# A change to a kernel

A Trainium2 kernel in raw Bass. Each change is traced through the code before it is run; then its result is given, and at the end why.

## The inputs

From the reference program:

~~~python
D_MODEL = 2048
BATCH = 1
SEQ = 256
DEPTH = 1
DEC_BATCH = 8
DEC_SEQ = 1
PAST_LEN = 2048
PAGE_SIZE = 128
S5_WIDTH = D_MODEL // 2
S5_GROUP = 16
S5_GROUPS = S5_WIDTH // S5_GROUP
S5_STATE = 64
HG_WIDTH = D_MODEL // 2
HG_HEAD_DIM = 128
HG_HEADS = HG_WIDTH // HG_HEAD_DIM
HG_CHUNK = 64
SPLIT_SIZES = (S5_WIDTH, HG_WIDTH, HG_WIDTH, HG_WIDTH, HG_WIDTH, D_MODEL, D_MODEL)
IN_COLS = sum(SPLIT_SIZES)
SPLIT_POINTS = tuple(np.cumsum(SPLIT_SIZES)[:-1].tolist())
N_GROUPS = 4
EXPERTS_PER_GROUP = 8
N_EXPERTS = N_GROUPS * EXPERTS_PER_GROUP
TOP_K = 2
D_EXPERT = 256
PLE_DIM = 256
DEEPNORM_ALPHA = (2 * DEPTH) ** 0.25
DEEPNORM_BETA = (8 * DEPTH) ** -0.25
LN_EPS = 1e-5
RMS_EPS = 1e-6
DT_MIN = 1e-3
DT_MAX = 1e-1
kernel_name = "s5_hgrn2_gated_parallel_hiermoe_decoder_step"
F32 = jnp.float32
~~~

The reference program's inputs, by name, type and shape:

~~~text
x_prompt: float32 [1, 256, 2048]
x_sample: float32 [8, 1, 2048]
p_prompt: float32 [1, 1, 256, 256]
p_sample: float32 [1, 8, 1, 256]
state_s5_re: float32 [1, 8, 64, 64]
state_s5_im: float32 [1, 8, 64, 64]
state_hgrn: float32 [1, 8, 8, 128, 128]
w_in: float32 [1, 2048, 9216]
s5_lambda_re: float32 [1, 64, 64]
s5_lambda_im: float32 [1, 64, 64]
s5_log_dt: float32 [1, 64]
s5_b_re: float32 [1, 64, 64, 16]
s5_b_im: float32 [1, 64, 64, 16]
s5_c_re: float32 [1, 64, 16, 64]
s5_c_im: float32 [1, 64, 16, 64]
s5_d: float32 [1, 1024]
s5_w_glu: float32 [1, 1024, 1024]
hg_lower_bounds: float32 [1, 1024]
hg_norm_gain: float32 [1, 128]
w_branch_a: float32 [1, 1024, 2048]
w_branch_b: float32 [1, 1024, 2048]
w_out: float32 [1, 2048, 2048]
ln1_gain: float32 [1, 2048]
ln1_bias: float32 [1, 2048]
w_group_router: float32 [1, 2048, 4]
b_group_router: float32 [1, 4]
w_expert_router: float32 [1, 2048, 32]
b_expert_router: float32 [1, 32]
w_exp_gate: float32 [1, 32, 2048, 256]
w_exp_up: float32 [1, 32, 2048, 256]
w_exp_down: float32 [1, 32, 256, 2048]
w_ple_proj: float32 [1, 256, 2048]
w_ple_gate: float32 [1, 2048, 2048]
ln2_gain: float32 [1, 2048]
ln2_bias: float32 [1, 2048]
~~~

## The kernel

This version passes the check below. Parts that the changes do not touch are left out, as marked.

~~~python
from contextlib import ExitStack
import numpy as np
import concourse.bass as bass
from concourse import mybir
F32 = mybir.dt.float32
F32R = mybir.dt.float32r
I32 = mybir.dt.int32
U32 = mybir.dt.uint32
ALU = mybir.AluOpType
ACT = mybir.ActivationFunctionType
AX_X = mybir.AxisListType.X
P = 128
D = 2048
KD = D // P
T = 256
NB = 8
NT = T + NB
HALF = 128
W = 1024
KW = W // P
NST = 32
# ... lines 22 to 70 left out
def build(nc, t, outs):
# ... lines 72 to 76 left out
    ZSZ = KW * NT * 4
# ... lines 78 to 80 left out
    R_AR = R_HI + RH * 8192
    assert R_AR + 59776 <= end
    used_const = [R_CONST]
    def at(name, off, shape, dt=F32):
        return nc.alloc_sbuf_tensor_at(name, shape, dt, offset=off)
    def const(name, shape, dt=F32):
        size = 4
        for s in shape[1:]:
            size *= s
        off = used_const[0]
        used_const[0] = off + (size + 31) // 32 * 32
        assert used_const[0] <= R_XT, name
        return at(name, off, shape, dt)
    ident = const("ident", [P, 128])
    lowtri = const("lowtri", [P, 128])
    iota = const("iota", [P, 128])
    ones = const("ones", [P, 128])
    small = const("small", [P, 16])
    maskJ, maskC, maskB, maskQ = small[:, 0:4], small[:, 4:6], small[:, 6:8], small[:, 8:16]
    router_at = used_const[0]
# ... lines 101 to 111 stand in the diff
    xs = const("xs", [P, 2, 256])
    fin_at = used_const[0]
# ... lines 114 to 119 stand in the diff
    mv = const("mv", [P, 3, 2])
    rstd = const("rstd", [P, 3])
    nmr = const("nmr", [P, 3])
    XT = at("XT", R_XT, [P, KD, NT])
    U = at("U", R_Z, [P, KW, NT])
    Q = at("Q", R_Z + ZSZ, [P, KW, NT])
    FG = at("FG", R_Z + 2 * ZSZ, [P, KW, NT])
    IV = at("IV", R_Z + 3 * ZSZ, [P, KW, NT])
    G = at("G", R_Z + 4 * ZSZ, [P, KW, NT])
    GA = at("GA", R_GAB, [P, KD, NT])
    GB = at("GB", R_GAB + KD * NT * 4, [P, KD, NT])
    XH = at("XH", R_GAB, [P, KD, NT], F32R)
    XL = at("XL", R_GAB + KD * NT * 4, [P, KD, NT], F32R)
    raw = at("raw", R_RAW, [P, RD, 2048])
    lo = at("lo", R_RAW, [P, RD, 2048], F32R)
    hi = at("hi", R_HI, [P, RH, 2048], F32R)
    xtok = at("xtok", R_AR, [P, 3, D])
    Pr = at("Pr", R_AR, [P, NST, HALF])
# ... lines 138 to 147 stand in the diff
    o = R_Z + 4 * ZSZ
    yblk = at("yblk", o, [P, 2, NST, 32])
    o = R_Z + ZSZ
    ptmp = at("ptmp", o, [P, NST, 64])
    o = R_Z + 2 * ZSZ
    ptmp2 = at("ptmp2", o, [P, NST, 64])
    bbz = at("bbz", o, [P, 2, NST, 16])
    btmp = at("btmp", o + 4096, [P, NST, 16])
# ... lines 156 to 161 left out
    ublk = at("ublk", o + 5664, [P, KW, 4, NB])
    st1 = at("st1", o + 6688, [P, 256])
    st2 = at("st2", o + 7712, [P, 256])
    assert o + 8736 <= R_AR + 59392
    PP = at("PP", R_AR, [P, HG, T])
    SS = at("SS", R_AR + 4096, [P, HG, T])
    kt = at("kt", R_AR + 8192, [P, 2, HG, T])
    qt = at("qt", R_AR + 16384, [P, 2, HG, T])
# ... lines 170 to 183 left out
    YGH = at("YGH", R_AR, [P, KW, NT], F32R)
    YGL = at("YGL", R_AR + 51328, [P, KW, NT], F32R)
    YAH = at("YAH", R_AR + 2 * ZSZ, [P, KW, NT], F32R)
    YAL = at("YAL", R_AR + 3 * ZSZ, [P, KW, NT], F32R)
    YBH = at("YBH", R_AR + 4 * ZSZ, [P, KW, NT], F32R)
    YBL = at("YBL", R_AR + 5 * ZSZ, [P, KW, NT], F32R)
# ... lines 190 to 197 left out
    plebuf = at("plebuf", sigtmp_at, [P, 4, NT])
# ... lines 199 to 202 left out
    assert R_AR + 52384 + 8192 <= end
# ... lines 204 to 211 left out
    gsil = at("gsil", masks_at, [P, FE])
    hid = at("hid", masks_at + 1024, [P, FE])
    hidT = at("hidT", masks_at + 2048, [P, 2, 128])
    combg = at("combg", masks_at + 3072, [P, 2])
# ... lines 216 to 226 left out
    diag = at("diag", sigtmp_at, [P, 2, NT])
    spread_ln = at("spread_ln", R_AR + 16384, [P, 2, NT])
    small_at = [router_at]
    def router_small(name, shape, dt=F32):
# ... lines 231 to 235 left out
        assert small_at[0] <= router_at + 2048, name
# ... lines 237 to 262 left out
    ln1 = const("ln1", [P, 2, KD])
    lnk = const("lnk", [P, 2, KD])
    warm = const("warm", [P, 1])
    oh = const("oh", [P, 3, GROUPS])
    mem = const("mem", [P, 3, NEXP])
    comb = const("comb", [P, 3, NEXP])
    rank = const("rank", [P, 3, NEXP])
    flagf = const("flagf", [P, 2])
    flag = const("flag", [P, 1], I32)
    order = const("order", [P, NEXP], I32)
    with ExitStack() as ctx:
        def sem(name):
            return ctx.enter_context(nc.semaphore(name))
        bank = [ctx.enter_context(nc.psum_tensor(f"bank{n}", [P, 512], F32)) for n in range(8)]
# ... lines 277 to 286 left out
        acc_read = [sem(f"bank{m}_read") for m in range(4)]
# ... lines 288 to 299 left out
        bu_ready, bu_read = sem("bu_ready"), sem("bu_read")
        xt_ready, xt_used = sem("s5_x_ready"), sem("s5_x_used")
        fin_read = sem("s5_last_columns_read")
# ... lines 303 to 338 left out
            if n < N_BB:
                return view(t["s5_w_glu"], (n - N_GLU) % 2, (n - N_GLU) // 2, 4, 512)
            if n < N_BA:
                return view(t["w_branch_b"], (n - N_BB) % 2, (n - N_BB) // 2, 4, 512)
            if n < N_O:
                return view(t["w_branch_a"], (n - N_BA) % 2, (n - N_BA) // 2, 4, 512)
            return view(t["w_out"], (n - N_O) % 4, (n - N_O) // 4, 4, 512)
        def ahead_of(n):
# ... lines 347 to 353 stand in the diff
        fin_at = {}
        for i in range(NST // 2):
            fin_at.setdefault(min(int(s5_time(2 * i + 1) + 1.5), S5_END), []).append(i)
        s5_pe = {}
        for i in range(NST // 2):
            events = [(s5_time(2 * i) - 0.5, "in", i)]
            if i < NST // 2 - 1:
                events.append((s5_time(2 * i + 2) + 0.25, "out", i))
            for when, what, pair in events:
                s5_pe.setdefault(int(4 * when + 1e-6), []).append((when, what, pair))
# ... lines 364 to 439 left out
        def _(pe):
            ring = [4, 5, 6, 7]
            def side(name):
                b = ring[0]
                ring.append(ring.pop(0))
# ... lines 445 to 448 left out
                return bank[b]
            def stored(name):
                side_read(pe, name)
            def mm(out, w, x, start, stop):
                return nc.tensor.matmul(out, w, x, start=start, stop=stop)
# ... lines 454 to 466 left out
            def dense_chunk(n, blk, nk, kq, last_kq, xh, xl, xraw, slot, hslot, ahead=None):
                for m in range(4):
                    if ahead is not None:
# ... lines 470 to 472 left out
                    for k in range(nk):
                        cols = slice(k * 512 + m * 128, k * 512 + (m + 1) * 128)
                        first, stop = kq == 0 and k == 0, last_kq and k == nk - 1
                        kx = kq * nk + k
                        if xh is None:
                            ins = mm(bank[m][:, 0:NT], raw[:, slot, cols], xraw[:, kx], first, stop)
                        else:
                            ins = mm3(bank[m][:, 0:NT], hi[:, hslot, cols], lo[:, slot, cols],
                                      xh[:, kx], xl[:, kx], first, stop)
                    if last_kq and m < 3:
                        ins.then_inc(acc_ready, 1)
# ... lines 484 to 495 stand in the diff
            ybank = {}
            def s5_out(i):
                k, pair = divmod(i, 2)
                if pair == 0:
                    ybank[k] = side(("y", k))
                pe.wait_ge(xt_ready, 2 * i + 2)
                for ri in range(2):
                    for j in (2 * pair, 2 * pair + 1):
                        last = mm(ybank[k][32 * j:32 * j + 32, 0:T], CT[:, ri, k, 32 * j:32 * j + 32],
                                  xpair[i % 2][:, j % 2, ri, :], ri == 0, ri == 1)
                        if ri == 1:
                            last.then_inc(xt_used, 1)
                for ri in range(2):
                    for j in (2 * pair, 2 * pair + 1):
                        xv = xs[:, ri, :].rearrange("p (b t) -> p b t", b=NB)[:, :, 4 * k + j]
                        last = mm(ybank[k][32 * j:32 * j + 32, T:NT], CT[:, ri, k, 32 * j:32 * j + 32], xv,
                                  ri == 0, ri == 1)
                if pair == 1:
# ... lines 514 to 517 left out
            def hgrn(hg, p):
                H0 = hg * HG
                what, hh = p if isinstance(p, tuple) else (p, None)
                if p == 0:
                    if hg:
                        ring[:] = [6, 7]
# ... lines 524 to 532 left out
                    for name, src, h0 in (("sv", IV, H0), ("sk", kk, 0)):
                        b = side((name, hg))
                        for hh in range(HG):
                            last = nc.tensor.transpose(b[0:NB, hh * 128:(hh + 1) * 128],
                                                       src[:, h0 + hh, T:NT], ident[:, :])
                        last.then_inc(misc_ready, 1)
                if p in range(8):
                    if p:
                        pe.wait_ge(h_q, 7 * hg + p)
                    else:
                        pe.wait_ge(bu_read, NST)
                    for hp in range(2):
# ... lines 545 to 547 left out
                        for q in range(4):
                            hh, c = 2 * hp + q // 2, q % 2
                            cs = slice(c * 128, (c + 1) * 128)
                            kl = kk[:, hh, cs] if p <= 1 else kt[:, p % 2, hh, cs]
                            ql = Q[:, H0 + hh, cs] if p == 0 else qt[:, p % 2, hh, cs]
                            last = mm(bank[4 + n % 2][:, q * 128:(q + 1) * 128], kl, ql, True, True)
# ... lines 554 to 572 left out
                if what == "outer":
                    if hh == 0:
                        stored(("sk", hg))
                        pe.wait_ge(h_scread, 16 * hg + 16)
                        ring.extend([4, 5])
# ... lines 578 to 583 left out
                if what == "sample":
# ... lines 585 to 591 left out
                    for s in range(NB):
                        rows = slice(32 * (s % 4), 32 * (s % 4) + 32)
                        last = mm(b[rows, s // 4 * 128:(s // 4 + 1) * 128], Q[:, H0 + hh, T + s - 31:T + s + 1],
# ... lines 595 to 617 left out
            for c in range(N_GLU):
# ... lines 619 to 643 left out
                if c == 9:
# ... lines 645 to 648 left out
                        stored((5, ri, 1))
                    stored((5, 0, 0))
                    for ri in range(2):
                        for k in range(KW):
                            last = mm(b[:, ri * 256 + k * 32:ri * 256 + (k + 1) * 32], BBT[:, ri, k, :],
                                      ublk[:, k].rearrange("p j b -> p (j b)"), True, True)
                    last.then_inc(misc_ready, 1)
                    for ri in range(2):
# ... lines 657 to 664 stand in the diff
                    pe.wait_ge(bu_read, NST)
                    ring[:] = [6, 7]
                    pe.wait_ge(yt_ready, KW)
                    b = side("fin")
                    pe.wait_ge(fin_read, NST // 2)
                    for ri in range(2):
                        last = nc.tensor.transpose(b[0:NST, ri * 128:(ri + 1) * 128], fin[:, ri, :],
                                                   ident[:, :])
# ... lines 673 to 692 left out
            def dense(n0, n1, blk0, kqs, xh, xl, after=None, parts=(0, 0)):
                for n in range(n0, n1):
# ... lines 695 to 699 left out
                    if after is not None and kq == 1 and blk > blk0:
                        after(blk - blk0 - 1)
                if after is not None:
                    after((n1 - n0) // kqs - 1)
            ring[:] = [6, 7, 4, 5]
# ... lines 705 to 709 left out
            ring.remove(7)
# ... lines 711 to 722 left out
            def raw_logits(j):
# ... lines 724 to 728 left out
                for J in range(4 * j, 4 * j + 4):
                    last = mm(bank[7][0:36, 0:NT], wrr[:, J], XT[:, J], J == 0, J == KD - 1)
# ... lines 731 to 751 left out
            def keep_clock(n):
                for i in range(n):
                    mm(bank[0][:, 0:NT], MH[:, i % 4, 0:128], MH[:, i % 4, :], True, True)
            def fixed_counts():
                b = side("fixed")
                pe.wait_ge(oh_ready, 2)
                for tt, (t0, tn) in enumerate(TOK):
                    cs = slice(tt * FIXED, (tt + 1) * FIXED)
# ... lines 760 to 765 left out
            def counts():
                b = side("rank")
                pe.wait_ge(oh_ready, 3)
                for tt, (t0, tn) in enumerate(TOK):
                    cs = slice(tt * NEXP, (tt + 1) * NEXP)
# ... lines 771 to 785 left out
            def ple_gate(cb, kq):
# ... lines 787 to 790 left out
                for m in range(4):
                    if kq == 0:
                        banks_free(m)
                    for k in range(4):
                        last = mm(bank[m][:, 0:NT], mslot[c % RM][:, k * 512 + m * 128:k * 512 + (m + 1) * 128],
# ... lines 796 to 799 left out
            def ple_projection(cb):
                c = m_at["pp", cb]
                m_landed(pe, c)
                for m in range(4):
                    pe.wait_ge(ple_sig, 4 * cb + m + 1)
                    for k in range(2):
                        last = mm(bank[m][:, 0:NT], mslot[c % RM][:, k * 512 + m * 128:k * 512 + (m + 1) * 128],
# ... lines 807 to 832 left out
            def slots(rnd, g):
                ne = len(PLANS[rnd][g])
                blk, half, _ = block_of(rnd, g)
                cols, buf = slice(half * 128, (half + 1) * 128), blk % 2
# ... lines 837 to 878 left out
            def gate_up(rnd, g, between):
# ... lines 880 to 889 left out
                for s in range(4):
# ... lines 891 to 898 left out
                    for k in range(4):
                        kx = 4 * s + k
                        for i in range(ne):
                            rows = slice(width * i, width * (i + 1))
                            x = place_in_block * 128 + width * i
                            w = mslot[slot[i] % RM].rearrange("p (i k f) -> p k i f", k=4, i=2)
                            last = mm(bank[4][rows, :].rearrange("p (i f) -> p i f", i=2),
# ... lines 906 to 909 left out
            def down(rnd, g, after=None):
# ... lines 911 to 913 left out
                for h, (n0, n1) in enumerate(pieces(rnd, g)):
                    if after is not None and h:
# ... lines 916 to 920 left out
                    for nb in range(n0, n1):
                        banks_free(nb)
                        for j in range(2):
                            for i in range(ne):
                                rows = slice(width * i, width * (i + 1))
                                at_ = (j * (n1 - n0) + nb - n0) * 512
                                last = mm(bank[nb][rows, :], hidT[:, j, rows],
# ... lines 928 to 998 left out
        def _(sp):
            cc = t["consts"]
            def small_inputs():
                with nc.allow_non_contiguous_dma(reason="three short vectors, a feature on each partition"):
                    sp.dma_start(dskip[:, :], t["s5_d"][0].rearrange("(k p) -> p k", p=P)).then_inc(s_vec, 16)
                    sp.dma_start(lbraw[:, :], t["hg_lower_bounds"][0].rearrange("(k p) -> p k", p=P)).then_inc(
                        s_vec, 16)
                    sp.dma_start(gnorm[:, :], t["hg_norm_gain"][0].rearrange("(k p) -> p k", p=P)).then_inc(s_vec, 16)
# ... lines 1007 to 1110 left out
        def _(pool):
            def state_view(x, h):
                return x[0, :, h].rearrange("b k v -> k b v")
            for k in range(KD):
                side_read(pool, ("x", k))
                nc.gpsimd.tensor_tensor(XL[:, k, :], XT[:, k, :], XH[:, k, :].bitcast(F32),
                                        ALU.subtract).then_inc(xt_done, 1)
            pool.wait_ge(trig_done, 3)
            for n, w in enumerate(LEVELS[:-1]):
                cr = Pr[:, :, w - 1:w].to_broadcast([P, NST, w])
                ci = Pi[:, :, w - 1:w].to_broadcast([P, NST, w])
                for i, (dst, x, y, op) in enumerate(((Pr, cr, ci, ALU.subtract), (Pi, ci, cr, ALU.add))):
                    tmp = ptmp[:, :, 0:w]
                    new = dst[:, :, w:2 * w]
                    nc.gpsimd.tensor_tensor(tmp, Pr[:, :, 0:w], x, ALU.mult).then_inc(tab_part, 1)
                    nc.gpsimd.tensor_tensor(new, Pi[:, :, 0:w], y, ALU.mult).then_inc(tab_part, 1)
# ... lines 1127 to 1129 left out
            pool.wait_ge(xt_used, NST)
# ... lines 1131 to 1140 left out
            pool.wait_ge(xt_used, NST)
# ... lines 1142 to 1186 left out
        def _(act):
# ... lines 1188 to 1206 left out
            def hgrn(hg, p):
# ... lines 1208 to 1227 left out
                if what == "sample":
                    b, read = side(("o", hg, hh))
                    nc.scalar.activation(O4[:, hh, 0:T], b[:, 0:T], ACT.Copy)
                    nc.scalar.activation(sq[:, hh, 0:T], b[:, 0:T], ACT.Square).then_inc(read, 1)
                    b, read = side(("os", hg, hh))
                    nc.scalar.activation(osam[:, hh % 2, :], b[:, 0:256], ACT.Copy).then_inc(read, 1)
                if what == "turn":
# ... lines 1235 to 1237 left out
                    nc.scalar.activation(sq[:, hh, T:NT], of_sample, ACT.Square).then_inc(read, 1)
# ... lines 1239 to 1244 left out
            for c in range(N_GLU):
# ... lines 1246 to 1248 left out
                if c == 1:
# ... lines 1250 to 1253 left out
                    nc.scalar.activation(lbraw[:, :], lbraw[:, :], ACT.Exp).then_inc(lb_exp, 1)
                if c == 2:
                    act.wait_ge(ang_ready, 2)
                    nc.scalar.activation(Pi[:, :, 0], par[:, 4], ACT.Sin).then_inc(trig_done, 1)
                    nc.scalar.activation(Pr[:, :, 0], par[:, 5], ACT.Sin).then_inc(trig_done, 1)
# ... lines 1259 to 1269 left out
                for i in fin_at.get(c, []):
                    act.wait_ge(xt_ready, 2 * i + 2)
                    nc.scalar.activation(fin[:, :, 2 * i:2 * i + 2],
                                         xpair[i % 2][:, :, :, T - 1].rearrange("p t r -> p r t"),
                                         ACT.Copy).then_inc(fin_read, 1)
                if c == S5_END + 1:
                    act.wait_ge(yt_ready, KW)
# ... lines 1277 to 1301 left out
            for n in range(N_GLU, N_END):
# ... lines 1303 to 1310 left out
                if n < N_BB and n % 2 == 1:
                    blk, b0 = (n - N_GLU) // 2, BLK_GLU
                    for m in range(4):
# ... lines 1314 to 1316 left out
                        nc.scalar.activation(sigtmp[:, k % 2, :], bank[m][:, 0:NT], ACT.Sigmoid).then_inc(
# ... lines 1318 to 1334 left out
                if n == N_END - 1:
                    to_htok(3)
                    act.wait_ge(logT_done, 1)
                    nc.scalar.activation(logT[:, :], bank[7][0:36, 0:NT], ACT.Copy).then_inc(logT_read, 1)
# ... lines 1339 to 1350 left out
            for half in range(2):
                ks = slice(8 * half, 8 * half + 8)
# ... lines 1353 to 1366 left out
            def ple_sigmoid(cb):
                if cb:
                    act.wait_ge(misc_ready, misc["ple", cb - 1, 2][0] + 1)
                for m in range(4):
# ... lines 1371 to 1374 left out
                    nc.scalar.activation(plebuf[:, m, :], bank[m][:, 0:NT], ACT.Sigmoid).then_inc(ple_sig, 1)
            def slots(rnd, g):
# ... lines 1377 to 1381 left out
                for i in range(ne):
                    rows = slice(width * i, width * (i + 1))
                    last = nc.scalar.activation(combg[rows, g % 2:g % 2 + 1], b[rows, i:i + 1], ACT.Copy)
                last.then_inc(read, 1)
            def gather(rnd, blk, u):
                b, read = side(("ga", rnd, blk, u))
                n = 128 * len(BLOCKS[rnd][blk])
                for k in range(2 * u, 2 * u + 2):
                    cs = slice(k % 2 * 256, k % 2 * 256 + n)
# ... lines 1391 to 1393 left out
            def store(rnd, g):
                for nb in range(4):
# ... lines 1396 to 1402 left out
                    nc.scalar.activation(outh[:, nb % 2, :], bank[nb][:, :], ACT.Copy).then_inc(out_high, 1)
            def silu(rnd, g):
                gate_up_done(act, rnd, g)
                nc.scalar.activation(gsil[:, :], bank[4][:, 0:FE], ACT.Silu).then_inc(silu_done, 1)
# ... lines 1407 to 1410 left out
            def expert_round(rnd):
# ... lines 1412 to 1416 left out
                for g in range(groups):
                    nxt = next_block(rnd, g)
                    early = 6 if nxt is not None else 0
# ... lines 1420 to 1434 left out
                    for u in range(early, 8 if nxt is not None else early):
# ... lines 1436 to 1462 left out
        def _(dve):
# ... lines 1464 to 1466 left out
            def link(ins):
                count[0] += 1
                ins.then_inc(chain, 1)
            def settle():
                dve.wait_ge(chain, count[0])
            def side(name):
                n, b, use = misc[name]
                dve.wait_ge(misc_ready, n + 1)
                return bank[b], misc_read[b]
            def low(n):
                s = split_count(n)
                dve.wait_ge(hi_done, s + 1)
                v.tensor_tensor(lo[:, n % RD, :], raw[:, n % RD, :], hi[:, s % RH, :].bitcast(F32),
                                ALU.subtract).then_inc(lo_done, 1)
# ... lines 1481 to 1487 left out
            def lower_bounds():
                dve.wait_ge(lb_exp, 1)
                link(v.reciprocal(oml[:, :], lbraw[:, :]))
                settle()
                link(v.tensor_tensor(oml[:, :], oml[:, :], lbraw[:, :], ALU.mult))
                settle()
                link(v.tensor_tensor(lb[:, :], oml[:, :], oml[:, :], ALU.subtract))
                settle()
                link(v.tensor_scalar(oml[:, :], lb[:, :], -1.0, 1.0, ALU.mult, ALU.add))
                settle()
            def params_1():
# ... lines 1499 to 1508 left out
                link(v.tensor_scalar(par[:, 6], par[:, 6], magic, None, ALU.subtract))
# ... lines 1510 to 1516 left out
            def params_2():
# ... lines 1518 to 1521 left out
                link(v.tensor_copy(mag[:, :], par[:, 3]))
                link(v.tensor_tensor(ab[:, 0], par[:, 3], Pr[:, :, 0], ALU.mult))
                link(v.tensor_tensor(ab[:, 1], par[:, 3], Pi[:, :, 0], ALU.mult))
# ... lines 1525 to 1538 left out
                link(v.tensor_tensor(par[:, 12], par[:, 12], par[:, 13], ALU.subtract))
# ... lines 1540 to 1543 left out
            def input_matrix():
                zr = par[:, 10].unsqueeze(2).to_broadcast([P, NST, 16])
                zi = par[:, 12].unsqueeze(2).to_broadcast([P, NST, 16])
                dve.wait_ge(s_bc, 16 * 6)
                for ri, (x, y, op) in enumerate(((0, 1, ALU.subtract), (1, 0, ALU.add))):
# ... lines 1549 to 1566 left out
            def last_powers(i, steps):
# ... lines 1568 to 1570 left out
                cr = Pr[:, :, w - 1:w].to_broadcast([P, NST, w])
                ci = Pi[:, :, w - 1:w].to_broadcast([P, NST, w])
                dst, x, y, op = ((Pr, cr, ci, ALU.subtract), (Pi, ci, cr, ALU.add))[i]
                new = dst[:, :, w:2 * w]
                if 0 in steps:
                    link(v.tensor_tensor(ptmp2[:, :, :], Pr[:, :, 0:w], x, ALU.mult))
                if 1 in steps:
                    link(v.tensor_tensor(new, Pi[:, :, 0:w], y, ALU.mult))
# ... lines 1579 to 1582 left out
            def spread_u():
                for m in range(4):
                    dve.wait_ge(acc_read[m], 2)
                for j in range(4):
                    last = v.tensor_tensor(ublk[:, :, j, :], U[:, :, T:NT],
                                           maskJ[:, j:j + 1].unsqueeze(2).to_broadcast([P, KW, NB]), ALU.mult)
                last.then_inc(ublk_ready, 1)
            def sample_states():
# ... lines 1591 to 1594 left out
                ar = ab[:, 0].unsqueeze(1).to_broadcast([P, NB, NST])
                ai = ab[:, 1].unsqueeze(1).to_broadcast([P, NB, NST])
                for ri, (x, y, op) in enumerate(((ar, ai, ALU.subtract), (ai, ar, ALU.add))):
                    link(v.tensor_tensor(bt(st1[:, :]), bt(sT[:, 0]), x, ALU.mult))
                    link(v.tensor_tensor(bt(st2[:, :]), bt(sT[:, 1]), y, ALU.mult))
                    settle()
                    link(v.tensor_tensor(st1[:, :], st1[:, :], st2[:, :], op))
                    settle()
                    link(v.tensor_tensor(xs[:, ri].rearrange("p (b t) -> p t b", b=NB),
                                         st1[:, :].rearrange("p (b t) -> p t b", b=NB),
                                         b[:, ri * 256:(ri + 1) * 256].rearrange("p (t b) -> p t b", b=NB),
                                         ALU.add))
# ... lines 1607 to 1648 stand in the diff
                b, read = side(("y", k))
                v.scalar_tensor_tensor(out=U[:, k, :], in0=U[:, k, :], scalar=dskip[:, k:k + 1],
                                       in1=b[:, 0:NT], op0=ALU.mult, op1=ALU.add).then_inc(read, 1)
                if k == KW - 1:
                    side_read(dve, ("y", k - 1))
                    side_read(dve, ("y", k))
                    settle()
                    v.memset(told, 0.0).then_inc(yt_ready, KW)
            def level(hg, i):
# ... lines 1658 to 1660 left out
                qv = Q[:, H0:H0 + HG, 0:T]
                kv = kk[:, :, 0:T]
# ... lines 1663 to 1671 left out
                else:
                    for h in range(HG):
                        link(v.tensor_tensor(
                            qt[:, i % 2, h].rearrange("p (b u w) -> p b u w", u=2, w=w)[:, :, 1, :],
                            Q[:, H0 + h, 0:T].rearrange("p (b u w) -> p b u w", u=2, w=w)[:, :, 1, :],
# ... lines 1677 to 1679 left out
                    else:
                        for h in range(HG):
                            last = v.tensor_tensor(
                                kt[:, i % 2, h].rearrange("p (b u w) -> p b u w", u=2, w=w)[:, :, 0, :],
                                kk[:, h, 0:T].rearrange("p (b u w) -> p b u w", u=2, w=w)[:, :, 0, :],
# ... lines 1685 to 1691 left out
                nb_ = HG * T // (2 * w)
# ... lines 1693 to 1698 left out
            def scores(hg, i):
                for hp in range(2):
# ... lines 1701 to 1706 left out
                    v.copy_predicated(
                        Sc[:, 2 * hp:2 * hp + 2].rearrange("p h c t -> p (h c) t"),
                        masks[:, i, :].bitcast(U32).unsqueeze(1).to_broadcast([P, 4, 128]),
                        bank[4 + n % 2][:, :].rearrange("p (q t) -> p q t", q=4)).then_inc(h_scread, 1)
            def spread(hg, hh):
# ... lines 1712 to 1715 left out
                v.tensor_tensor(svblk[:, :, :],
                                svq[:, hh * 128:(hh + 1) * 128].bitcast(F32).unsqueeze(1).to_broadcast([P, NB, 128]),
                                maskQ.unsqueeze(2).to_broadcast([P, NB, 128]),
                                ALU.mult).then_inc(h_blk, 1)
            def sample_lows(hg):
                for n, (name, dst, quads) in enumerate((("sv", svq, (32, 96)), ("sk", skq, (64, 96)))):
                    b, read = side((name, hg))
                    dve.wait_ge(h_kvh, 4 * hg + 2 * n + 2)
                    for r0 in quads:
                        last = v.tensor_tensor(dst[r0:r0 + NB, :], b[0:NB, :], dst[0:NB, :].bitcast(F32),
                                               ALU.subtract)
# ... lines 1727 to 1730 left out
            def hgrn(hg, p):
                H0 = hg * HG
                what, hh = p if isinstance(p, tuple) else (p, None)
                if p == 0:
                    for m in range(4):
                        dve.wait_ge(acc_read[m], 6)
                    if hg == 0:
                        lower_bounds()
                        dve.wait_ge(xt_used, NST)
                    for h in range(H0, H0 + HG):
                        link(v.tensor_scalar(FG[:, h, :], FG[:, h, :], oml[:, h:h + 1], lb[:, h:h + 1],
# ... lines 1742 to 1749 left out
                    link(v.tensor_copy(PP[:, :, :], FG[:, H0:H0 + HG, 0:T]))
# ... lines 1751 to 1755 left out
                if p in range(1, 8):
                    if p < 7:
                        level(hg, p + 1)
                    else:
                        dve.wait_ge(h_sc, 16 * hg + 14)
                        v.tensor_tensor(kt[:, 0], kk[:, :, 0:T], SS[:, :, :], ALU.mult).then_inc(h_kts, 1)
                        link(v.tensor_tensor(qt[:, 0], Q[:, H0:H0 + HG, 0:T], PP[:, :, :], ALU.mult))
# ... lines 1763 to 1766 left out
                if p == 9:
# ... lines 1768 to 1770 left out
                    for h in range(HG):
                        last = v.scalar_tensor_tensor(out=Sf[:, h, :], in0=S0[:, h, :],
                                                      scalar=PP[:, h, T - 1:T], in1=b[:, h * 128:(h + 1) * 128],
# ... lines 1774 to 1779 left out
                if what == "outer":
                    h = H0 + hh
                    dve.wait_ge(h_stq[h % 2], 16 * (h // 2 + 1))
                    for half in range(2):
                        b, read = side(("ou", hg, hh, half))
                        for s in range(4):
                            bs = half * 4 + s
                            last = v.scalar_tensor_tensor(out=stS[:, h % 2, bs, :], in0=stS[:, h % 2, bs, :],
                                                          scalar=FG[:, h, T + bs:T + bs + 1],
# ... lines 1789 to 1805 left out
                if p == "norm":
                    for m in range(4):
                        dve.wait_ge(acc_read[m], 10)
                    for hh in range(HG):
                        b, read = side(("rb", hg, hh))
                        h = H0 + hh
                        v.scalar_tensor_tensor(out=O4[:, hh, :], in0=O4[:, hh, :], scalar=gnorm[:, 0:1],
# ... lines 1813 to 1818 left out
            for c in range(N_GLU):
                if c + 1 < 4 * SPLIT_IN:
                    low(c + 1)
                if c == 0:
                    dve.wait_ge(dt_exp, 1)
                    v.tensor_copy(parnat[:, 2, :].rearrange("t (g n) -> t g n", g=2),
                                  dtn[:, :].unsqueeze(2).to_broadcast([NST, 2, 64])).then_inc(dt_wide, 1)
                if c == 1:
                    params_1()
                    dve.wait_ge(s_vec, 48)
                    v.tensor_tensor(lbraw[:, :], lbraw[:, :], lbraw[:, :], ALU.subtract).then_inc(lb_diff, 1)
# ... lines 1830 to 1845 left out
                for tau in s5_at.get(c, []):
                    s5(tau)
                    if tau % 4 == 1 and tau > 4:
                        s5_y(tau // 4 - 1)
                if c == S5_END:
                    s5_y(KW - 1)
# ... lines 1852 to 1859 left out
                for hg, p in hg_at.get(c, []):
                    hgrn(hg, p)
                    if (hg, p) == (1, ("turn", 3)):
                        for i in range(2):
                            js = slice(4 * i, 4 * i + 4)
                            dve.wait_ge(a_hi, 1 + i)
                            v.tensor_tensor(YGL[:, js, :], U[:, js, :], YGH[:, js, :].bitcast(F32),
                                            ALU.subtract).then_inc(a_lo, 1)
# ... lines 1868 to 1870 left out
            v.tensor_tensor(YBL[:, :, :], G[:, :, :], YBH[:, :, :].bitcast(F32), ALU.subtract).then_inc(a_lo, 1)
            def groups_of_tokens():
# ... lines 1873 to 1894 left out
                v.tensor_tensor(gex[:, :, :], logit[:, :, 0:4], gmx[:, :, 0:1].to_broadcast([P, 3, 4]),
                                ALU.subtract).then_inc(gm_neg, 1)
# ... lines 1897 to 1899 left out
                last = v.tensor_tensor(oh[:, :, :], iota[:, 0:4].unsqueeze(1).to_broadcast([P, 3, 4]),
# ... lines 1901 to 1903 left out
            def experts_of_tokens():
                link(v.tensor_tensor(inall[:, :, :].rearrange("p t (g e) -> p t g e", g=GROUPS),
                                     logit[:, :, 4:36].rearrange("p t (g e) -> p t g e", g=GROUPS),
                                     oh[:, :, :].unsqueeze(3).to_broadcast([P, 3, GROUPS, EPG]), ALU.mult))
# ... lines 1908 to 1916 left out
                v.tensor_tensor(rsm[:, :, 0], emx[:, :, 1], emx[:, :, 0], ALU.subtract).then_inc(e_diff, 1)
# ... lines 1918 to 2050 left out
            for n in range(N_GLU, N_END):
                for ahead in ahead_of(n):
                    low(ahead)
                if N_GLU < n <= N_BB and n % 2 == 0:
# ... lines 2055 to 2057 left out
                    v.tensor_tensor(YAL[:, js, :], U[:, js, :], YAH[:, js, :].bitcast(F32),
                                    ALU.subtract).then_inc(a_lo, 1)
                if N_BA < n <= N_O and n % 2 == 0:
# ... lines 2061 to 2063 left out
                    v.tensor_tensor(ML[:, js, :], GA[:, js, :], MH[:, js, :].bitcast(F32),
                                    ALU.subtract).then_inc(a_lo, 1)
# ... lines 2066 to 2075 left out
                if N_BB <= n < N_BA and n % 2 == 1:
                    for m in range(4):
                        J = 4 * ((n - N_BB) // 2) + m
                        summed(dve, BLK_BB + J // 4, m)
                        v.tensor_tensor(GB[:, J, :], bank[m][:, 0:NT], GB[:, J, :], ALU.mult).then_inc(
                            acc_read[m], 1)
                if N_BA <= n < N_O and n % 2 == 1:
                    blk = (n - N_BA) // 2
                    for m in range(4):
                        J = 4 * blk + m
                        summed(dve, BLK_BA + blk, m)
                        v.tensor_tensor(GA[:, J, :], bank[m][:, 0:NT], GA[:, J, :], ALU.mult).then_inc(
# ... lines 2088 to 2094 left out
                if N_O <= n and (n - N_O) % 4 == 3:
                    for m in range(4):
                        J = n - N_O - 3 + m
                        summed(dve, BLK_O + J // 4, m)
                        v.scalar_tensor_tensor(out=XT[:, J, :], in0=XT[:, J, :], scalar=ALPHA,
                                               in1=bank[m][:, 0:NT], op0=ALU.mult, op1=ALU.add).then_inc(
# ... lines 2101 to 2141 left out
            def sample_low():
                dve.wait_ge(h_high, 1)
                v.tensor_tensor(hS[32:32 + NB], by_k(htok[0:NB, 2, :]), hS[0:NB].bitcast(F32),
                                ALU.subtract).then_inc(split_done, 1)
            def prompt_lows():
                for half in range(2):
                    ks = slice(8 * half, 8 * half + 8)
                    for tt in range(2):
                        dve.wait_ge(h_high, 2 + 2 * half + tt)
                        v.tensor_tensor(hL[:, tt, ks], by_k(htok[:, tt, :])[:, ks], hH[:, tt, ks].bitcast(F32),
                                        ALU.subtract).then_inc(split_done, 1)
# ... lines 2153 to 2179 left out
            def ple_product(cb):
                for m in range(4):
# ... lines 2182 to 2185 left out
                    v.tensor_tensor(plebuf[:, m, :], bank[m][:, 0:NT], plebuf[:, m, :], ALU.mult).then_inc(
# ... lines 2187 to 2215 left out
            def store(rnd, g, nb):
                dve.wait_ge(out_high, 4 * (first_group[rnd] + g) + nb + 1)
                v.tensor_tensor(outl[:, nb % 2, :], bank[nb][:, :], outh[:, nb % 2, :].bitcast(F32),
                                ALU.subtract).then_inc(out_low, 1)
# ... lines 2220 to 2238 left out
            def expert_round(rnd):
# ... lines 2240 to 2250 left out
                for g in range(groups):
                    if (rnd, g) == (0, 1):
                        dve.wait_ge(zeroed, 6)
                    if (rnd, g) == (0, groups - 1):
                        dve.wait_ge(row_high, 1)
                        v.tensor_tensor(rowlo[:, :], ln2row[:, :], rowhi[:, :].bitcast(F32),
                                        ALU.subtract).then_inc(row_low, 1)
# ... lines 2258 to 2301 left out
            def final_norm(again):
# ... lines 2303 to 2316 left out
                for tt, (t0, tn) in enumerate(TOK):
                    for step in range(2):
                        for half in range(2):
                            cs = slice(1024 * half, 1024 * (half + 1))
                            if step == 0:
                                v.scalar_tensor_tensor(out=ynorm[0:tn, tt, cs], in0=atok[0:tn, tt, cs],
                                                       scalar=mv[0:tn, tt, 0:1], in1=ln2[0:tn, 0, cs],
                                                       op0=ALU.subtract, op1=ALU.mult).then_inc(gained, 1)
# ... lines 2325 to 2359 left out
~~~

## The check

Each version is built for the chip and then run in the instruction-level simulator with its race detector on. The run must end, and the outputs must be finite and agree with the reference within bounds. A version can fail by a data race, a semaphore race, a deadlock, NaN or inf, wrong values, a read of memory that it has not written, or a refusal by the build. The simulator fills memory that was never written with NaN and refuses most reads of bytes that still belong to an earlier tile. The race detector takes semaphore waits and drains, with what follows from them, as order. Queue order serves between TensorE's matmuls and transposes, except in the row-tile case below; on another engine it does not order a compute instruction's write after an earlier compute instruction's read, whatever the distance. It also counts as data races, when nothing orders them, two engines on one PSUM bank and 32-partition quadrant, reads included; two matmuls from different row tiles of one tiling mode into one bank and quadrant; and two Pool instructions in which different Q7 cores both read or both write the same 16 partitions, the cores being counted from each operand's start partition. A wait on an engine's compute instruction covers its earlier compute instructions. Most reads of SBUF or PSUM bytes last written under another tensor's name are refused, padding included.

## Change 1, to the kernel above

~~~diff
--- before.py
+++ after.py
@@ -101,11 +101,6 @@
     used_const[0] += 2048
     masks_at = used_const[0]
     masks = const("masks", [P, 8, 128])
-    dskip = const("dskip", [P, KW])
-    gnorm = const("gnorm", [P, 1])
-    lbraw = const("lbraw", [P, KW])
-    lb = const("lb", [P, KW])
-    oml = const("oml", [P, KW])
     sigtmp_at = used_const[0]
     sigtmp = const("sigtmp", [P, 2, NT])
     xs_at = used_const[0]
@@ -114,6 +109,11 @@
     fin = const("fin", [P, 2, NST])
     finT_at = used_const[0]
     finT = const("finT", [NST, 2, 128])
+    dskip = const("dskip", [P, KW])
+    gnorm = const("gnorm", [P, 1])
+    lbraw = const("lbraw", [P, KW])
+    lb = const("lb", [P, KW])
+    oml = const("oml", [P, KW])
     ab = const("ab", [P, 2, NST])
     mag = const("mag", [P, NST])
     stats = const("stats", [P, 3, 4, 6])
@@ -138,10 +138,10 @@
     Pi = at("Pi", R_AR + 16384, [P, NST, HALF])
     BBT = at("BBT", R_AR + 32768, [P, 2, KW, 128])
     CT = at("CT", R_AR + 40960, [P, 2, KW, 128])
-    wA = at("wA", R_AR + 49152, [P, 2, T])
-    wB = at("wB", R_AR + 51200, [P, 2, T])
-    ws = at("ws", R_AR + 53248, [P, 2, T])
-    xpair = [at("xpair0", R_AR + 55296, [P, 2, 2, T]), at("xpair1", masks_at, [P, 2, 2, T])]
+    wA = at("wA", R_AR + 49152, [P, 2, 2, T])
+    wB = at("wB", R_AR + 53248, [P, 2, 2, T])
+    assert router_at + 8192 <= sigtmp_at + 2 * NT * 4
+    xpair = [at("xpair0", router_at, [P, 2, 2, T]), at("xpair1", router_at + 4096, [P, 2, 2, T])]
     o = R_Z + 3 * ZSZ
     braw = at("braw", o, [P, 2, NST, 16])
     craw = at("craw", o + 4096, [P, 2, KW, 64])
@@ -347,7 +347,7 @@
             return (n + 1,) if n + 1 < N_END else ()
         s5_at = {}
         def s5_time(tau):
-            return 13 + 1.5 * tau if tau < 21 else 43.75 + 0.75 * (tau - 20)
+            return 13 + 1.3 * tau if tau < 24 else 43.75 + 0.75 * (tau - 23)
         for tau in range(NST):
             s5_at.setdefault(int(s5_time(tau) + 1e-6), []).append(tau)
         S5_END = int(s5_time(NST - 1)) + 1
@@ -484,12 +484,12 @@
                 ins.then_inc(chunk_used, 1)
             def s5_in(i):
                 if i >= 1:
-                    pe.wait_ge(bu_read, 2 * i - 1)
+                    pe.wait_ge(bu_read, 2 * i)
                 for ri in range(2):
                     for tau in (2 * i, 2 * i + 1):
                         k, j = divmod(tau, 4)
                         rows = slice(32 * j, 32 * j + 32)
-                        last = mm(bank[4 + tau % 3][:, ri * T:(ri + 1) * T], BBT[rows, ri, k, :],
+                        last = mm(bank[4 + tau % 2][:, ri * T:(ri + 1) * T], BBT[rows, ri, k, :],
                                   U[rows, k, 0:T], True, True)
                         if ri == 1:
                             last.then_inc(bu_ready, 1)
@@ -657,8 +657,8 @@
                         stored((6, ri, 0))
                         stored((6, ri, 1))
                 if c == 10:
-                    ring[:] = [7]
-                    for b in (4, 5, 6):
+                    ring[:] = [6, 7]
+                    for b in (4, 5):
                         pe.wait_ge(misc_read[b], uses[b])
                 if c == S5_END:
                     s5_out(NST // 2 - 1)
@@ -1607,42 +1607,55 @@
                     settle()
                 v.memset(told, 0.0).then_inc(read, 1)
             def s5(tau):
-                dve.wait_ge(bu_ready, tau + 1)
-                bu = bank[4 + tau % 3][:, :].rearrange("p (r t) -> p r t", r=4)
-                x = xpair[tau // 2 % 2][:, tau % 2]
+                i, second = divmod(tau, 2)
+                pair = slice(2 * i, 2 * i + 2)
+                x = xpair[i % 2]
+                def four(z):
+                    return z.rearrange("p r (h t) -> p (r h) t", h=2)
                 def tab(tb):
-                    return tb[:, tau, :].unsqueeze(1).to_broadcast([P, 2, HALF])
-                def four(x):
-                    return x.rearrange("p r (h t) -> p (r h) t", h=2)
-                link(v.tensor_tensor(four(wA[:, :, :]), bu, Pr[:, tau, :].unsqueeze(1).to_broadcast([P, 4, HALF]),
-                                     ALU.mult))
-                if tau:
-                    dve.wait_ge(xt_ready, tau)
-                v.tensor_tensor(four(wB[:, :, :]), bu, Pi[:, tau, :].unsqueeze(1).to_broadcast([P, 4, HALF]),
-                                ALU.mult).then_inc(bu_read, 1)
-                dve.wait_ge(bu_read, tau + 1)
-                link(v.tensor_tensor(wA[:, 0], wA[:, 0], wB[:, 1], ALU.add))
-                link(v.tensor_tensor(wA[:, 1], wA[:, 1], wB[:, 0], ALU.subtract))
-                settle()
-                if tau >= 4:
-                    dve.wait_ge(xt_used, tau - 3)
-                    dve.wait_ge(fin_read, tau // 2 - 1)
-                m = mag[:, tau:tau + 1].to_broadcast([P, HALF])
-                for h in range(2):
+                    return tb[:, pair, :].unsqueeze(2).to_broadcast([P, 2, 2, HALF])
+                def scans(h):
                     hs = slice(h * HALF, (h + 1) * HALF)
-                    for ri in range(2):
-                        init = 0.0 if h == 0 else x[:, ri, HALF - 1:HALF]
-                        link(v.tensor_tensor_scan(ws[:, ri, hs], m, wA[:, ri, hs], init, ALU.mult, ALU.add))
+                    for q in range(2):
+                        m = mag[:, 2 * i + q:2 * i + q + 1].to_broadcast([P, HALF])
+                        for ri in range(2):
+                            init = 0.0 if h == 0 else x[:, q, ri, HALF - 1:HALF]
+                            link(v.tensor_tensor_scan(wA[:, q, ri, hs], m, wA[:, q, ri, hs], init,
+                                                      ALU.mult, ALU.add))
                     settle()
-                    link(v.tensor_tensor(x[:, :, hs], ws[:, :, hs], tab(Pr), ALU.mult))
-                    link(v.tensor_tensor(wB[:, :, hs], ws[:, :, hs], tab(Pi), ALU.mult))
+                def turn_back(h):
+                    hs = slice(h * HALF, (h + 1) * HALF)
+                    link(v.tensor_tensor(x[:, :, :, hs], wA[:, :, :, hs], tab(Pr), ALU.mult))
+                    link(v.tensor_tensor(wB[:, :, :, hs], wA[:, :, :, hs], tab(Pi), ALU.mult))
                     settle()
-                    link(v.tensor_tensor(x[:, 0, hs], x[:, 0, hs], wB[:, 1, hs], ALU.subtract))
-                    last = v.tensor_tensor(x[:, 1, hs], x[:, 1, hs], wB[:, 0, hs], ALU.add)
-                    if h == 0:
-                        link(last)
-                        settle()
-                last.then_inc(xt_ready, 1)
+                    link(v.tensor_tensor(x[:, :, 0, hs], x[:, :, 0, hs], wB[:, :, 1, hs], ALU.subtract))
+                    return v.tensor_tensor(x[:, :, 1, hs], x[:, :, 1, hs], wB[:, :, 0, hs], ALU.add)
+                if not second:
+                    for q in range(2):
+                        dve.wait_ge(bu_ready, 2 * i + q + 1)
+                        bu = bank[4 + q][:, :].rearrange("p (r t) -> p r t", r=4)
+                        if i and q == 0:
+                            dve.wait_ge(xt_ready, 2 * i)
+                        for z, tb in ((wA, Pr), (wB, Pi)):
+                            last = v.tensor_tensor(four(z[:, q]), bu,
+                                                   tb[:, 2 * i + q, :].unsqueeze(1).to_broadcast([P, 4, HALF]),
+                                                   ALU.mult)
+                            if z is wA:
+                                link(last)
+                        last.then_inc(bu_read, 1)
+                    dve.wait_ge(bu_read, 2 * i + 2)
+                    link(v.tensor_tensor(wA[:, :, 0], wA[:, :, 0], wB[:, :, 1], ALU.add))
+                    link(v.tensor_tensor(wA[:, :, 1], wA[:, :, 1], wB[:, :, 0], ALU.subtract))
+                    settle()
+                    scans(0)
+                    return
+                if i >= 2:
+                    dve.wait_ge(xt_used, 2 * i - 2)
+                    dve.wait_ge(fin_read, i - 1)
+                link(turn_back(0))
+                settle()
+                scans(1)
+                turn_back(1).then_inc(xt_ready, 2)
             def s5_y(k):
                 if k == 0:
                     dve.wait_ge(s_vec, 48)
~~~

### Trace

1. The diff, in order.
   - Constants: `dskip, gnorm, lbraw, lb, oml` move from between `masks` and `sigtmp` to after `finT`.
   - Buffers: `wA` and `wB` become `[P, 2, 2, T]`, `ws` is removed, and both `xpair` buffers sit at `router_at` and `router_at + 4096`.
   - `s5_time`: slope 1.3 up to tau 23, then 0.75.
   - `s5_in`: waits `bu_read >= 2 * i` and uses banks 4 and 5.
   - c == 10: the ring becomes [6, 7]; waits remain for banks 4 and 5.
   - `s5`: the even tau loads and rotates a pair and scans half 0; the odd tau turns back, scans half 1 and adds 2 to `xt_ready`.

2. Constant sizes. Router takes 2048 bytes, `masks` 8*128*4 = 4096, `sigtmp` 2*264*4 = 2112. They are now contiguous: 8256 bytes against the 8192 that the new assert asks for. The five vectors take 32 bytes each wherever they stand, so total use does not grow. `plebuf` needs 4*264*4 = 4224 bytes from `sigtmp_at`; `sigtmp` + `xs` + `fin` is 2112 + 2048 + 256 = 4416, so it stays short of the moved `dskip`. Hidden aliases at `finT_at` cannot be checked.

3. Space for `wA` and `wB`. They end at R_AR + 57344, inside the old span that ran to 59392. Temporaries such as `ublk`, `st1`, `st2` may lie there. Does `wB` overwrite an `st1` still being read? The last reader is the linked add into `xs`, followed by `settle()`. PE's read of `ublk` precedes the bank increment that `sample_states` uses through that add. These end before chunk 13.

4. New homes of `xpair`. xpair1 covers the second half of `masks` and 2048 bytes of `sigtmp`; xpair0 covers the router bytes and the first half of `masks`. Masks were already under xpair1, including the final pair 15, so the loader had to follow that pair's readers. Its lines are left out, but completion of pair 15 covers pair 14 on PE and ACT.
   Is `sigtmp` written too early? The printed write is in the GLU loop from `N_GLU`. ACT has by then waited `yt_ready` at KW, which follows the y banks and hence PE's reads. ACT's own last reads increment `fin_read`; PE waits for 16 of them before the transposes, whose result comes back through the misc bank. Early users of the router bytes are unseen.

5. PSUM. Pair 0: PE writes tau 0 to bank 4 from rows 0:32 and tau 1 to bank 5 from rows 32:64; different banks, so no row-tile conflict. Pair 1 uses rows 64:96 in bank 4 after `bu_read >= 2`. That count comes after DVE has read both banks, which itself followed `bu_ready` 1 and 2. Pair 15 waits for 30. DVE may read bank 4 while PE finishes bank 5, which is a separate bank.

6. The y banks. y0 takes 6, y1 takes 7, y7 takes 7. Is the dropped explicit wait on bank 6 needed? The accumulation goes through `side`, part of whose body is hidden; the ring already rotated through four banks with it before chunk 10, and bank 7 was reused for every y. At the end `side_read` is called for both ("y", 6) and ("y", 7), covering banks 6 and 7 before `yt_ready`. The reset to [6, 7] then gives "fin" bank 6 after `yt_ready` at KW. No bank conflict results.

7. Hazards in the even step.
   - For i = 1, `wait_ge(xt_ready, 2)` precedes the first write of `wA` and `wB`, and the awaited instruction is the last reader of `wB`; it covers the earlier reads of `wA`.
   - `bu_read >= 2i + 2` covers all four products before the adds.
   - The first add writes ri 0 of `wA` and reads ri 1 of `wB`; the second uses ri 1 of `wA` and ri 0 of `wB`. They are disjoint.
   - `settle()` then precedes the in-place scans, each of which reads an element before replacing it at the same position.
   - The four scans touch disjoint (q, ri) rows, and another settle closes them.

8. Hazards in the odd step.
   - `turn_back(0)` writes x and `wB` half 0; readers of `wB` were settled.
   - A settle comes before the subtract and add, and `link(turn_back(0))` plus settle comes before `scans(1)` reads column 127 of x.
   - `turn_back(1)` touches only half 1 and `scans(1)` ends in a settle.
   - Its final add carries `xt_ready` +2; the subtract before it on DVE is covered by that wait.
   - Reuse: pair 2 waits `xt_used >= 2` and `fin_read >= 1`, exactly pair 0's readers. Pair 15 waits 28 and 14, exactly pairs 0 to 13. Between the two halves nothing else writes `wA`: `s5_y` only follows odd taus.

9. Values and shapes. With w as the scanned data, x0 = w0*Pr - w1*Pi and x1 = w1*Pr + w0*Pi, as before. The table goes [P, 2, HALF] to [P, 2, 1, HALF] to [P, 2, 2, HALF], matching (q, ri, t). Are three free dims legal for this instruction? The Trainium skill (DVE: scalar operands) names three 3-D patterns for it, and `inall` already uses [P, 3, GROUPS, EPG] in a `tensor_tensor`. All SBUF operands start at partition 0.

10. Schedule. s5(0) is at 13; s5(10) at 26.0; s5(23) at 42.9; s5(24) at 44.5; s5(31) at 49.75, so `S5_END` is 50.
    - PE issues in(i) at t(2i) - 0.5, needing DVE's step at t(2i - 2), at least 1.0 chunk earlier.
    - out(i), at t(2i + 2) + 0.25, needs t(2i + 1), again 1.0 earlier.
    - out(14) is at 49.25 and out(15) at 50.
    - s5(31) in chunk 49 needs out(13) at 47.75 and the fin copy 13 at chunk 48.
    - y6 is read at 48.25 after out(13); y7 at 50.
    Could DVE in 49 wait on work queued behind itself? None of these does. Copy 15 is in ACT chunk 50, after s5(31). The HGRN schedule's dependence on `S5_END` is in left-out lines; its printed start still waits `xt_used >= NST`.

11. Weighing. No fault follows from the printed lines. The riskiest new access is xpair1 over `sigtmp`, ordered by `act.wait_ge(yt_ready, KW)` and the fin chain; the remaining uncertainty is an unseen early user of the router or `sigtmp` bytes, or the hidden HGRN timetable. The forecast is that the version passes.

Verdict before the run: it passes the check (chance of passing: 77 in 100).

### Result

The version passed the check. It also gave the right result on a Trainium2 chip.

## Why change 1 passed

A near version read memory that it had not written, or went out of bounds:

~~~text
RuntimeError: Attempt to read data for sbuf tensor dskip_55 (id: 12) accessed memory that's potentially conflicting with
  - xpair1_91 (line 85, 
~~~

From that version to this one:

~~~diff
--- before.py
+++ after.py
@@ -102,9 +102,4 @@
     masks_at = used_const[0]
     masks = const("masks", [P, 8, 128])
-    dskip = const("dskip", [P, KW])
-    gnorm = const("gnorm", [P, 1])
-    lbraw = const("lbraw", [P, KW])
-    lb = const("lb", [P, KW])
-    oml = const("oml", [P, KW])
     sigtmp_at = used_const[0]
     sigtmp = const("sigtmp", [P, 2, NT])
@@ -115,4 +110,9 @@
     finT_at = used_const[0]
     finT = const("finT", [NST, 2, 128])
+    dskip = const("dskip", [P, KW])
+    gnorm = const("gnorm", [P, 1])
+    lbraw = const("lbraw", [P, KW])
+    lb = const("lb", [P, KW])
+    oml = const("oml", [P, KW])
     ab = const("ab", [P, 2, NST])
     mag = const("mag", [P, NST])
~~~

The easiest place to break was the space under the new `xpair` pair, which runs from `router_at` to `router_at + 8192`. In this version the router takes 2048 bytes, `masks` 4096 and `sigtmp` 2112, so xpair1 (bytes 4096 to 8192) lies only on the second half of `masks` and the first 2048 bytes of `sigtmp`. The printed `sigtmp` write comes after `act.wait_ge(yt_ready, KW)`.

The near version kept `dskip`, `gnorm`, `lbraw`, `lb` and `oml` between `masks` and `sigtmp`. They sat at bytes 6144 to 6304, inside xpair1. `dskip` is loaded once by DMA and must last until `s5_y(KW - 1)`, while pair 1 already writes xpair1 before `s5_y(0)` reads it. The message names exactly `dskip_55` and `xpair1_91`; that the read is the one in `s5_y` is likely. The assert does not catch this: there `sigtmp_at + 2 * NT * 4` is byte 8416, so the assert bounds only the end.

Declaring the five vectors after `finT` removes the overlap. The deciding rule, that most reads of bytes last written under another tensor's name are refused, comes from the stated check and the message. The layout comes from the code. On a chip the near version would likely have fed S5 data into the `dskip` product (not run).

The trace in hindsight. Steps 2 and 4 decided it. Step 2 found `masks` and `sigtmp` contiguous, 8256 bytes with the router against 8192, and step 4 placed xpair1 on 2048 bytes of each. That leaves no vector under the pair buffers, although neither step says that the old order would have put `dskip` there. Step 3's end of the `st1` and `ublk` work before chunk 13, step 4's mask loader and step 6's `side` body rested on left-out lines. The result settles, for these runs, the early users of the router and `sigtmp` bytes, aliases at `finT_at`, the three free dims of the new `tensor_tensor` operands and the unseen HGRN timetable.

To carry over. When a buffer is laid over a run of separately declared constants, list every tensor between its first and last byte with its last read; an assert on the end of the run does not show that what lies inside is dead.
